# A change to a kernel

A Trainium2 kernel in raw Bass. Each change is traced through the code before it is run; then its result is given, and at the end why.

## The inputs

From the reference program:

~~~python
D_MODEL = 1024
BATCH = 1
SEQ = 256
DEPTH = 1
D_MIX = D_MODEL
D_CONV = D_MIX // 2
CONV_GROUPS = 8
D_GLA = D_MIX - D_CONV
GLA_HEADS = 4
HEAD_V = D_GLA // GLA_HEADS
HEAD_K = HEAD_V // 2
D_GLA_K = GLA_HEADS * HEAD_K
GATE_RANK = 16
GATE_NORMALIZER = 16.0
CHUNK = 64
D_FF = 2816
CONV_WIDTH = 3
EPS = 1e-6
SPLIT_SIZES = (D_CONV, D_CONV, D_CONV,
               D_GLA_K, D_GLA_K, D_GLA, D_GLA,
               GATE_RANK, GATE_RANK)
D_IN = sum(SPLIT_SIZES)
DEPTH_2 = 2
HEAD_DIM = 64
N_HEADS_TOTAL = D_MODEL // HEAD_DIM
N_HEADS_FOX = N_HEADS_TOTAL // 2
N_HEADS_SB = N_HEADS_TOTAL - N_HEADS_FOX
N_HEADS_SWA = N_HEADS_TOTAL
N_KV_SWA = max(1, N_HEADS_SWA // 8)
WINDOW = 128
Q_BLOCK = 128
ROPE_THETA = 500000.0
ROPE_DIM = HEAD_DIM // 4
D_FF_2 = ((8 * D_MODEL // 3 + 127) // 128) * 128
N_EXPERTS = 8
TOP_K = 2
D_FF_EXPERT = 7 * D_MODEL // 2
D_PLE = 256
LN_EPS = 1e-5
N_EVEN = (DEPTH_2 + 1) // 2
N_ODD = DEPTH_2 // 2
DEEPNORM_ALPHA = (2.0 * DEPTH_2) ** 0.25
def setup_inputs(seed=0):
    out = dict(first_inputs(seed))
    for name, value in second_inputs(seed + 1).items():
        if name != "x":
            out[name + "_2"] = value
    return out
def setup_inputs(seed=0):
    import zlib
    import numpy as np
    out = dict(_drawn_inputs(seed))
    spreads = {}
    factors = {'gate_bias_fwd': 3.655, 'gate_bias_bwd': 3.135, 'c_sinks_2': 7.821, 'router_b_2': 6.476}
    for name, (base, spread) in spreads.items():
        noise = np.random.default_rng([zlib.crc32(name.encode()), seed]).standard_normal(out[name].shape)
        drawn = base * np.exp(spread * noise) if base else spread * noise
        out[name] = jnp.asarray(drawn.astype(out[name].dtype))
    for name, factor in factors.items():
        out[name] = (out[name] * factor).astype(out[name].dtype)
    return out
~~~

## The kernel

This version passes the check below. Parts that the changes do not touch are left out, as marked.

~~~python
from contextlib import ExitStack
import concourse.bass as bass
from concourse import mybir
ALU = mybir.AluOpType
ACT = mybir.ActivationFunctionType
F32 = mybir.dt.float32
F32R = mybir.dt.float32r
I32 = mybir.dt.int32
U32 = mybir.dt.uint32
AX_X = mybir.AxisListType.X
P = 128
SEQ, D = 256, 1024
NT = SEQ // P
KD = D // P
NB = 512
RING = 4
# ... lines 17 to 36 left out
N_EXP, D_EXP, D_PLE = 8, 3584, 256
KE = D_EXP // P
ITEMS = N_EXP + 3
ALPHA = 4.0 ** 0.25
SB_SETS = 3
SCW = 3 * P
NEG = -1.0e30
DECAY = 1.0 / 16.0
N_STREAM = ["w_in", "w_out", "w_up", "w_down", "ab_in", "ab_out", "ffn_up", "ffn_down", "ple0", "qkv", "c_out",
            "moe", "ple1"]
def weight_plan(w):
    def wide(m, k, n0, n):
        step = min(k, CHUNK // n) if n < NB else CHUNK // NB
        return (n0, n, [(k0, min(step, k - k0), m) for k0 in range(0, k, step)])
    def project(m, k, n):
        return [wide(m, k, n0, min(NB, n - n0)) for n0 in range(0, n, NB)]
    def gated(m):
        out = []
        for n0 in range(0, D_FF, NB):
            n = min(NB, D_FF - n0)
# ... lines 57 to 66 stand in the diff
        ("ab_in", project(w["ab_in"], KD, AB_IN)), ("ab_out", project(w["ab_out"], KD, D)),
        ("ffn_up", gated(w["ffn_up"])), ("ffn_down", project(w["ffn_down"], KF, D)),
        ("ple0", ple(0)),
        ("qkv", project(w["qkv"], KD, SWA_IN)), ("c_out", project(w["c_out"], KD, D)),
        ("moe", []), ("ple1", ple(1)),
    ]
MOE_PAIRS = D_EXP // NB
# ... lines 74 to 76 left out
def build(nc, a, out, upto="end"):
    weights = dict(
        w_in=a["w_in"][0], w_out=a["w_out"][0], w_up=a["w_up"][0], w_down=a["w_down"][0],
        ab_in=a["ab_w_in_2"][0], ab_out=a["ab_w_out_2"][0], ffn_up=a["ffn_w_gate_up_2"][0],
        ffn_down=a["ffn_w_down_2"][0], qkv=a["c_w_qkv_2"][0], c_out=a["c_w_out_2"][0],
        ple_gate=[a["ple_w_gate_2"][0], a["ple_w_gate_2"][1]],
        ple_proj=[a["ple_w_proj_2"][0], a["ple_w_proj_2"][1]],
# ... lines 84 to 87 left out
    live = set(N_STREAM[:stop])
    phase, chunk0 = {}, {}
    c = b = 0
    for name, blocks in plan:
        phase[name], chunk0[name] = [], c
        for n0, n, pieces in blocks:
            phase[name].append((b, c, n0, n, pieces))
            b, c = b + 1, c + len(pieces)
    N_STATIC = c
    width = {cc + i: n * nk for bl in phase.values() for _, cc, _, n, ps in bl for i, (_, nk, _) in enumerate(ps)}
    LOOPS = {"w_in": (3, 2 * NB), "ab_in": (3, 2 * NB), "w_up": (5, NB), "ffn_up": (5, NB)}
    with ExitStack() as ctx:
        free = [-(-nc.sbuf_base // 64) * 64]
        TOP = 229344
        def nbytes(shape):
            n = 4
            for s in shape[1:]:
                n *= s
            return -(-n // 32) * 32
# ... lines 107 to 113 left out
        def layout(first, *specs):
            made = []
            for name, shape, dt in specs:
                made.append(at(name, shape, dt, first))
                first += nbytes(shape)
            return made
        sems = {}
        def S(name):
            if name not in sems:
                sems[name] = ctx.enter_context(nc.semaphore(name))
            return sems[name]
# ... lines 125 to 141 left out
        stat = sb("stat", [P, 16])
        bn = sb("bn", [P, NT, 2, 6])
# ... lines 144 to 147 left out
        at_phase = at_xt + 2 * nbytes([P, KD, SEQ])
        xt_hi, xt_lo = layout(at_xt, ("xt_hi", [P, KD, SEQ], F32R), ("xt_lo", [P, KD, SEQ], F32R))
        (junk,) = layout(at_xt, ("junk", [P, NT, D], F32))
        (p0, logd, tmp0, cum, e1, e2, e3, qk0, conv_w, gate_w, dec, ss8) = layout(
            at_phase, ("p0", [P, NT, D_IN], F32), ("logd", [P, NT, NB], F32), ("tmp0", [P, NT, NB], F32),
# ... lines 153 to 155 left out
        o_logd = at_phase + nbytes([P, NT, D_IN])
        (kout, st, lrt) = layout(
            o_logd, ("kout", [P, NT, NB], F32),
            ("st", [P, 2, 2, 2 * NT, P], F32),
            ("lrt", [2 * RANK + 1, SEQ], F32))
        (state, q_half) = layout(
            at_xt, ("state", [P, 4, 4, HEAD_V], F32), ("q_half", [P, 2, 4, SEQ], F32))
        (ht_hi, ht_lo, ug, uv, cw, cw_rows) = layout(
            at_phase, ("ht_hi", [P, KF, SEQ], F32R), ("ht_lo", [P, KF, SEQ], F32R), ("ug", [P, 4, SEQ], F32),
            ("uv", [P, 4, SEQ], F32), ("cw", [P, 3, 2 * KF], F32), ("cw_rows", [2 * KF, 3, P], F32))
        (p1, qk1, pt, stick, mask_fox, neg_head, ct, fbias, lf, cq, smx, mask_sb, keep_sb) = layout(
            at_phase, ("p1", [P, NT, AB_IN], F32), ("qk1", [P, 8, SEQ], F32), ("pt", [P, 2, SCW], F32),
# ... lines 168 to 170 left out
            ("keep_sb", [P, SCW], F32))
        (s_all,) = layout(at_xt, ("s_all", [P, N_AB, SCW], F32))
        (p2, qk2, pt2, mask_swa, kdup, rope, rtmp, smx2, sink, s_more) = layout(
            at_phase, ("p2", [P, NT, SWA_IN], F32), ("qk2", [P, 10, SEQ], F32), ("pt2", [P, 2, SCW], F32),
# ... lines 175 to 183 stand in the diff
            ("mg", [P, NB], F32), ("mh", [P, 2, NB], F32), ("rw", [P, KD, N_EXP], F32))
        (ys_hi, ys_lo, sel, selt, gslot) = layout(
            at_xt, ("ys_hi", [P, D], F32R), ("ys_lo", [P, D], F32R), ("sel", [P, NT, P], F32R),
            ("selt", [P, SEQ], F32R), ("gslot", [P, 1], F32))
        psum = ctx.enter_context(nc.psum_tensor("psum", [P, 8, NB], F32))
        acc = [[psum[:, 2 * s + t, :] for t in range(NT)] for s in range(2)]
        scr = psum[:, 4:8, :]
# ... lines 191 to 200 left out
        R_ITEM = MOE_CHUNKS // RING
        def item_width(k):
            down = MOE_UP_CHUNKS <= k < MOE_CHUNKS
            return NB * MOE_DOWN[(k - MOE_UP_CHUNKS) % len(MOE_DOWN)] if down else CHUNK
# ... lines 205 to 207 left out
        def split_loop(eng, name, body, me=None, unroll=False):
            bl = phase[name]
            if name in LOOPS and not unroll:
                trips, _ = LOOPS[name]
# ... lines 212 to 225 left out
        def wait_used(eng, c, r=0):
            eng.wait_ge(S("w_used"), RING + c + RING * r)
        def wait_evacuated(eng, bb, r=0):
            eng.wait_ge(S(f"acc_free{bb % 2}"), bb // 2 + 2 + r)
        def last_block(name):
            return phase[name][-1][0]
        def wait_phase_evacuated(eng, name):
            wait_evacuated(eng, last_block(name))
            wait_evacuated(eng, last_block(name) - 1)
        def end_chunk(name):
            _, cc, _, _, ps = phase[name][-1]
            return cc + len(ps)
        @block.sync
        def _(sp):
            for t in range(NT):
                sp.dma_start(x[:, t, :], a["x"][0, t * P:(t + 1) * P, :]).then_inc(S(f"x_landed{t}"), 16)
            def load(k, r, src, nk, n):
                sp.wait_ge(S("lo_ready"), k + 1 + RING * r)
                sp.dma_start(w_raw[:, k % RING, 0:nk * n].rearrange("p (k n) -> p k n", n=n), src)\
                  .then_inc(S(f"w_landed{k % RING}"), 16)
            def loads(name, r0=0):
                def body(blocks, r):
                    for _, cc, n0, n, ps in blocks:
                        for i, (k0, nk, m) in enumerate(ps):
                            load(cc + i, r + r0, m[k0 * P:(k0 + nk) * P, sl(ncol(name, n0, r), n)]
                                 .rearrange("(k p) n -> p k n", p=P), nk, n)
                split_loop(sp, name, body)
            for name in N_STREAM[:min(stop, 11)]:
                loads(name)
            if "moe" in live:
                def expert(e, r):
                    k = N_BEFORE_MOE
                    for j in range(MOE_PAIRS):
                        for n0 in (j * NB, D_EXP + j * NB):
                            for k0 in (0, 4):
                                load(k, r, moe_up[bass.ds(e, 1), k0 * P:(k0 + 4) * P, n0:n0 + NB]
                                     .rearrange("e (k p) n -> p (e k) n", p=P), 4, NB)
                                k += 1
                    for n0 in (0, NB):
                        k0 = 0
                        for nk in MOE_DOWN:
                            load(k, r, moe_down[bass.ds(e, 1), k0 * P:(k0 + nk) * P, n0:n0 + NB]
                                 .rearrange("e (k p) n -> p (e k) n", p=P), nk, NB)
                            k, k0 = k + 1, k0 + nk
                with sp.Fori(0, N_EXP) as i:
                    expert(i, i * R_ITEM)
                sp.wait_ge(S("routed"), 1)
                n_items = sp.value_load(route_i[0:1, 3:4], min_val=N_EXP, max_val=ITEMS)
                for j in range(ITEMS - N_EXP):
                    with sp.If(n_items > N_EXP + j):
                        e = sp.value_load(route_i[0:1, j:j + 1], min_val=0, max_val=N_EXP - 1)
                        expert(e, (N_EXP + j) * R_ITEM)
# ... lines 278 to 286 stand in the diff
            return scr[:, 2 * (c_ % 2) + i // 4, (i % 4) * P:(i % 4 + 1) * P]
        gains = [("norm_mix_pre", 0), ("norm_mix_post", 0), ("norm_ffn_pre", 0), ("norm_ffn_post", 0),
                 ("ln_mix_g_2", 0), ("ln_mix_b_2", 0), ("ln_ffn_g_2", 0), ("ln_ffn_b_2", 0),
                 ("ln_mix_g_2", 1), ("ln_mix_b_2", 1), ("ln_ffn_g_2", 1), ("ln_ffn_b_2", 1)]
        @block.gpsimd
        def _(pool):
            def one(ins):
                pool.drain()
            def gain_row(i):
# ... lines 296 to 298 left out
                pool.dma_start(gain[:, i % 2, :], a[g][l:l + 1, :].broadcast_to([P, D]))\
# ... lines 300 to 319 left out
            for src, r, cc in (("gate_up_fwd", 0, 0), ("gate_up_bwd", RANK, N_GK)):
                pool.dma_start(gate_w[r:r + RANK, cc:cc + N_GK], a[src][0]).then_inc(S("gate_w_landed"), 16)
            for src, cc in (("gate_bias_fwd", 0), ("gate_bias_bwd", N_GK)):
                pool.dma_start(gate_w[2 * RANK:2 * RANK + 1, cc:cc + N_GK], a[src]).then_inc(S("gate_w_landed"), 16)
# ... lines 324 to 331 left out
            for bb in (0, 1, 2):
                wait_evacuated(pool, bb)
# ... lines 334 to 336 left out
            one(pool.tensor_tensor(gc, gc, gv, ALU.mult))
            pool.memset(gv, 0.0)
            one(pool.memset(ya, 0.0))
            for dst, src in ((gv[1:P, :, :], gc[0:P - 1, :, :]), (gv[0:1, 1:2, :], gc[P - 1:P, 0:1, :]),
                             (ya[0:P - 1, :, :], gc[1:P, :, :]), (ya[P - 1:P, 0:1, :], gc[0:1, 1:2, :])):
                pool.dma_start(dst, src).then_inc(S("shift_landed"), 16)
            pool.wait_ge(S("shift_landed"), 64)
            for dst, tap in ((ya, 2), (gv, 0), (gc, 1)):
                for t in range(NT):
                    pool.tensor_tensor(dst[:, t, :], dst[:, t, :], conv_w[:, tap, :], ALU.mult)
            one(None)
            one(pool.tensor_tensor(gv, gv, gc, ALU.add))
            one(pool.tensor_tensor(ya, ya, gv, ALU.add))
            pool.tensor_tensor(ya, ya, p0[:, :, C_GB:C_GB + D_HALF], ALU.mult).then_inc(S("ya_ready"), 1)
# ... lines 351 to 356 stand in the diff
            if "ab_in" in live:
                for i in (4, 5):
                    gain_row(i)
                wait_phase_evacuated(pool, "w_down")
# ... lines 361 to 368 left out
                    keep(t[:, SEQ:SCW], [[1, P]], -1, -1, fill)
                keep(neg_head[:], [[1, N_AB], [0, P]], 0, -1, 0.0)
                keep(neg_head[:], [[-1, N_AB], [0, P]], 0, 1, 0.0)
                pool.drain().then_inc(S("ab_masks_ready"), 1)
# ... lines 373 to 382 stand in the diff
                pool.dma_start(rope[:], a["rope"].rearrange("c (t p) n -> p c t n", p=P)).then_inc(S("rope_landed"), 16)
                pool.dma_start(sink[:], a["c_sinks_2"].broadcast_to([P, N_SWA])).then_inc(S("sink_landed"), 16)
                one(pool.memset(mask_swa[:], 0.0))
                keep(mask_swa[:, 0:P], [[-1, P]], 0, 1, NEG)
                keep(mask_swa[:, P:SCW], [[-1, SEQ]], P, 1, NEG)
                keep(mask_swa[:, P:SCW], [[1, SEQ]], -1, -1, NEG)
                pool.drain().then_inc(S("swa_mask_ready"), 1)
            if "moe" in live:
                for i in (10, 11):
# ... lines 392 to 400 stand in the diff
            for s in range(2):
                act.sem_inc(S(f"acc_free{s}"), 1)
            def copy(o, i, func=ACT.Copy, **kw):
                return act.activation(o, i, func, **kw)
            def round_chunk(k, r, n):
                act.wait_ge(S(f"w_landed{k % RING}"), 16 * (k // RING + 1) + 16 * r)
                wait_used(act, k - RING + 1, r)
                copy(w_hi[:, k % RING, 0:n], w_raw[:, k % RING, 0:n]).then_inc(S("hi_ready"), 1)
            def round_to(c, r=0):
                while me.chunk < (c if me.looping else min(c, me.cap)):
                    round_chunk(me.chunk, r, CHUNK if me.looping else width[me.chunk])
                    me.chunk += 1
            def root(n):
                act.wait_ge(S("ms_ready"), n + 1)
                copy(stat[:, 2:4], stat[:, 0:2], ACT.Sqrt).then_inc(S("root_ready"), 1)
            def operand(m):
                for j in range(4):
                    act.wait_ge(S("t_ready"), 4 * m + j + 1)
                    copy(xt_hi[:, 4 * (j % 2):4 * (j % 2) + 4, (j // 2) * P:(j // 2 + 1) * P],
                         scr[:, j, :].rearrange("p (k n) -> p k n", n=P)).then_inc(S("xt_hi_ready"), 1)
            def evacuate(name, dst):
                def body(blocks, r):
                    for bb, cc, n0, n, ps in blocks:
                        round_to(cc + len(ps) + 2, r)
                        wait_used(act, cc + len(ps), r)
                        for t in range(NT):
                            i = copy(dst[:, t, sl(ncol(name, n0, r), n)], acc[bb % 2][t][:, 0:n])
                        i.then_inc(S(f"acc_free{bb % 2}"), 1)
# ... lines 429 to 435 left out
            def squares(name):
                for bb, cc, n0, n, ps in phase[name]:
                    round_to(cc + len(ps) + 2)
                    wait_used(act, cc + len(ps))
# ... lines 440 to 457 left out
            copy(lrt[0:2 * RANK, :], scr[0:2 * RANK, 0, 0:SEQ]).then_inc(S("lrt_ready"), 1)
            act.wait_ge(S("qk_t"), 1)
            copy(qk0[:, 0:2, :], scr[:, 1, :].rearrange("p (f n) -> p f n", n=SEQ), scale=HEAD_K ** -0.5)
            copy(qk0[:, 2:4, :], scr[:, 2, :].rearrange("p (f n) -> p f n", n=SEQ)).then_inc(S("qk0_ready"), 1)
# ... lines 462 to 474 left out
            for t in range(NT):
                act.wait_ge(S("kout_t"), t + 1)
                copy(kout[:, t, :], scr[:, 3 * t, :]).then_inc(S("kout_ready"), 1)
# ... lines 478 to 530 left out
            if "ab_in" in live:
# ... lines 532 to 535 left out
                for g in range(2):
                    for tile in range(4):
                        act.wait_ge(S("ab_t"), 4 * g + tile + 1)
                        copy(qk1[:, 2 * tile:2 * tile + 2, :], scr[:, tile, :].rearrange("p (f n) -> p f n", n=SEQ),
# ... lines 540 to 560 left out
            def up_gated(blocks, r):
                (bg, cg, n0, n, _), (bv, cv, _, _, _) = blocks
                j, nc_ = n0 // NB, n // P
                round_to(cv + 2)
                wait_used(act, cv)
                if j:
                    act.wait_ge(S("h_ready"), KP + j)
                copy(ug[:, 0:nc_, :], acc_tall(bg % 2, nc_), ACT.Silu).then_inc(S(f"acc_free{bg % 2}"), 1)
# ... lines 569 to 595 stand in the diff
                operand(7)
                evacuate("qkv", p2)
                for j in range(3):
                    act.wait_ge(S("swa_t"), j + 1)
                    nb = 4 if j < 2 else 2
                    if j < 2:
                        copy(qk2[:, 4 * j:4 * j + 4, :], scr[:, 2 * (j % 2):2 * (j % 2) + 2, :]
                             .rearrange("p b (f n) -> p (b f) n", n=SEQ), scale=DH ** -0.5)\
                            .then_inc(S("qk2_ready"), 1)
                    else:
                        copy(qk2[:, 8:10, :], scr[:, 0, :].rearrange("p (f n) -> p f n", n=SEQ))\
# ... lines 607 to 616 left out
            def take_item(n, k, r):
                act.wait_ge(S("gathered"), 3 * n + 1)
                copy(xg_hi[:], scr[:, 2:4, :].rearrange("p b (k n) -> p (b k) n", n=P)).then_inc(S("xg_hi_ready"), 1)
                rounds(k, k + 2, r)
                act.wait_ge(S("gathered"), 3 * n + 3)
                copy(selt[:], scr[:, 2, 0:SEQ])
                copy(gslot[:], scr[:, 2, SEQ:SEQ + 1]).then_inc(S("selt_ready"), 1)
            def item(i):
# ... lines 625 to 641 left out
                for n in range(2):
# ... lines 643 to 645 left out
                    wait_used(act, c0 + end, r)
                    copy(ys_hi[:, n * NB:(n + 1) * NB], psum[:, 4 + n, :], scale=gslot[:, 0:1])\
                        .then_inc(S("ys_hi_ready"), 1)
                take_item(i + 1, k, r)
# ... lines 650 to 655 stand in the diff
                n_items = act.value_load(route_i[0:1, 3:4], min_val=N_EXP, max_val=ITEMS)
                rounds(0, 2, 0)
                take_item(0, 2, 0)
                with act.Fori(0, ITEMS) as i:
                    with act.If(i < n_items):
# ... lines 661 to 664 left out
            if "ple1" in live:
                me.chunk += RING
                ple(1, 10, n_items * R_ITEM)
        @block.vector
        def _(dve):
            me = Place()
            dve.sem_inc(S("lo_ready"), RING)
            TT, STT, TS = dve.tensor_tensor, dve.scalar_tensor_tensor, dve.tensor_scalar
            used_rows = [0]
            def split_chunk(k, r, n):
                dve.wait_ge(S("hi_ready"), k + 1 + RING * r)
                TT(w_lo[:, k % RING, 0:n], w_raw[:, k % RING, 0:n], w_hi[:, k % RING, 0:n].bitcast(F32), ALU.subtract)\
                    .then_inc(S("lo_ready"), 1)
            def round_to(c, r=0):
                while me.chunk < (c if me.looping else min(c, me.cap)):
                    split_chunk(me.chunk, r, CHUNK if me.looping else width[me.chunk])
                    me.chunk += 1
            def operand(m):
                for j in range(4):
                    dve.wait_ge(S("xt_hi_ready"), 4 * m + j + 1)
                    o = (slice(None), slice(4 * (j % 2), 4 * (j % 2) + 4), slice((j // 2) * P, (j // 2 + 1) * P))
                    TT(xt_lo[o], scr[:, j, :].rearrange("p (k n) -> p k n", n=P), xt_hi[o].bitcast(F32), ALU.subtract)\
# ... lines 687 to 698 left out
            def rms_before(n, i):
# ... lines 700 to 702 left out
                for t in range(NT):
                    STT(y[:, t, :], x[:, t, :], stat[:, 4 + t:5 + t], g, ALU.mult, ALU.mult)
                    dve.drain().then_inc(S("t_source"), 1)
                dve.sem_inc(S("gain_used"), 1)
            def rms_after(n, i, name, done):
                dve.wait_ge(S("sq_ready"), 2 * (n + 1))
                TT(stat[:, 6:8], stat[:, 8:10], stat[:, 10:12], ALU.add)
# ... lines 710 to 712 left out
                for t in range(NT):
                    for bb, _, n0, w_, _ in phase[name]:
                        k = STT(y[:, t, n0:n0 + w_], acc[bb % 2][t], stat[:, 4 + t:5 + t], g[:, n0:n0 + w_], ALU.mult, ALU.mult)
                        if t == NT - 1:
                            k.then_inc(S(f"acc_free{bb % 2}"), 1)
                    dve.drain()
                    TT(x[:, t, :], x[:, t, :], y[:, t, :], ALU.add)
                    dve.drain().then_inc(S(done), 1)
                dve.sem_inc(S("gain_used"), 1)
            def add_half(h, part):
                cols = slice(h * NB, (h + 1) * NB)
                for t in range(NT):
                    k = STT(x[:, t, cols], x[:, t, cols], ALPHA, part(t), ALU.mult, ALU.add)
                dve.drain()
                for t in range(NT):
                    dve.bn_stats(bn[:, t, h, :], x[:, t, cols])
            def follow_add(name):
                for bb, cc, n0, n, ps in phase[name]:
                    round_to(cc + len(ps) + 2)
# ... lines 732 to 738 stand in the diff
                dve.drain()
                TS(stat[:, 0:2], stat[:, 9:12:2], LN_EPS, None, ALU.add)
# ... lines 741 to 747 stand in the diff
                dve.sem_inc(S("gain_used"), 2)
            def follow(name):
                def body(blocks, r):
                    for bb, cc, n0, n, ps in blocks:
                        round_to(cc + len(ps) + 2, r)
# ... lines 753 to 755 left out
            round_to(2)
# ... lines 757 to 761 left out
            STT(logd[:], psum[:, 0:2, :], 0.0, tmp0[:], ALU.min, ALU.subtract).then_inc(S("logd_ready"), 1)
# ... lines 763 to 767 left out
            for d, last in ((0, GLA_CHUNK - 1), (1, 0)):
                for f in (2 * d, 2 * d + 1):
                    v = chunks(cum[:])[:, f, :, :]
                    i = TT(chunks(e3[:])[:, f, :, :], v[:, :, last:last + 1].broadcast_to([P, 4, GLA_CHUNK]), v, ALU.subtract)
# ... lines 772 to 777 left out
            for n, (e, q) in enumerate(((e1, 0), (e2, 2), (e3, 2))):
# ... lines 779 to 791 left out
            for step in range(3):
                for g in range(4):
                    src, dst = (step, step + 1) if g < 2 else (3 - step, 2 - step)
# ... lines 795 to 800 left out
            dve.sem_inc(S("state_ready"), 1)
            dve.sem_inc(S("e2_free"), 1)
# ... lines 803 to 805 left out
            TS(ss8[:, 0, :], ss8[:, 2, :], 1.0 / HEAD_V, RMS_EPS, ALU.mult, ALU.add).then_inc(S("o_ms"), 1)
# ... lines 807 to 829 left out
            def up_conv(blocks, r):
                (bg, cg, n0, n, _), (bv, cv, _, _, _) = blocks
                j, nc_ = n0 // NB, n // P
                def outer_taps(h, u, bb):
# ... lines 834 to 840 left out
                    dve.sem_inc(S(f"acc_free{bb % 2}"), 1)
                round_to(cv + 2)
                outer_taps(0, ug, bg)
                dve.sem_inc(S("gate_conv"), 1)
# ... lines 845 to 850 left out
            def split_h(q, j, nc_):
                dve.wait_ge(S("ht_hi_ready"), q + 1)
                o = (slice(None), slice(4 * j, 4 * j + nc_))
                TT(ht_lo[o], uv[:, 0:nc_, :], ht_hi[o].bitcast(F32), ALU.subtract).then_inc(S("ht_ready"), 1)
# ... lines 855 to 901 left out
            if "ab_in" in live:
# ... lines 903 to 918 left out
                wide = lambda m: m[:].unsqueeze(1).broadcast_to([P, 2, SCW])
                def softplus(g):
# ... lines 921 to 924 left out
                    TT(s_, s_, wide(keep_sb), ALU.mult)
                    dve.drain().then_inc(S("sb_sp"), 1)
                def masked_exponents(g):
                    dve.wait_ge(S("sb_exponent"), g + 1)
                    TT(stick[:, g % SB_SETS], sb_banks(g), wide(mask_sb), ALU.add)
# ... lines 930 to 943 left out
                dve.sem_inc(S("t_source"), NT)
            if "ab_out" in live:
                operand(4)
                follow_add("ab_out")
                layer_norm(4, 4)
            def up_gated(blocks, r):
                (bg, cg, n0, n, _), (bv, cv, _, _, _) = blocks
                j, nc_ = n0 // NB, n // P
                round_to(cv + (cv - cg) + 2)
                wait_evacuated(dve, bg)
                wait_used(dve, cv + (cv - cg))
                dve.drain()
# ... lines 956 to 982 stand in the diff
                dve.sem_inc(S("ple_x"), 1)
            if "qkv" in live:
                dve.sem_inc(S("t_source"), NT)
                operand(7)
# ... lines 987 to 992 left out
                for t in range(NT):
                    cs = [rope[:, k, t, :].unsqueeze(1).broadcast_to([P, 18, ROPE_HALF]) for k in range(2)]
                    for k, (v, f) in enumerate(((x1, 0), (x2, 1), (x2, 0), (x1, 1))):
                        TT(rt[k][:, t], v[:, t], cs[f], ALU.mult)
                dve.drain()
                TT(x1, rt[0], rt[1], ALU.subtract)
                TT(x2, rt[2], rt[3], ALU.add)
# ... lines 1000 to 1010 left out
                dve.sem_inc(S("t_source"), NT)
# ... lines 1012 to 1026 left out
            def take_item(n, k, r):
                dve.wait_ge(S("gathered"), 3 * n + 2)
                dve.tensor_copy(xg_lo[:], scr[:, 0:2, :].rearrange("p b (k n) -> p (b k) n", n=P)).then_inc(S("xg_ready"), 1)
                splits(k, k + 2, r)
            def item(i):
                c0, r = N_BEFORE_MOE, i * R_ITEM
                for j in range(MOE_PAIRS):
# ... lines 1034 to 1040 left out
                    TT(mh[:, j % 2, :], mg[:], psum[:, 2 * (j % 2) + 1, :], ALU.mult).then_inc(S("mh_ready"), 1)
# ... lines 1042 to 1047 left out
                for n in range(2):
# ... lines 1049 to 1052 left out
                    o = slice(n * NB, (n + 1) * NB)
                    STT(ys_lo[:, o], psum[:, 4 + n, :], gslot[:, 0:1], ys_hi[:, o].bitcast(F32), ALU.mult, ALU.subtract)\
                        .then_inc(S("ys_ready"), 1)
                for t in range(NT):
                    dve.wait_ge(S("scattered"), 2 * i + t + 1)
                    TT(y[:, t, :], y[:, t, :], psum[:, 2 * t:2 * t + 2, :].rearrange("p b n -> p (b n)"), ALU.add)\
                        .then_inc(S("y_added"), 1)
                take_item(i + 1, k, r)
                dve.drain()
            def lo_h(i, j):
                dve.wait_ge(S("mh_hi_ready"), MOE_PAIRS * i + j + 1)
                TT(mh_lo[:, 4 * j:4 * j + 4, :], psum[:, 6 + j % 2, :].rearrange("p (k n) -> p k n", n=P),
                   mh_hi[:, 4 * j:4 * j + 4, :].bitcast(F32), ALU.subtract).then_inc(S("mh_split"), 1)
# ... lines 1066 to 1071 left out
            cnt, over, over_before, pick, tmp8, eid8, one8 = (row8(k) for k in range(7))
            eidf = route[:, 226:230]
            cur = route[:, 230:234]
            idxf = route[:, 234:250].rearrange("p (t e) -> p t e", e=8)
            if "moe" in live:
# ... lines 1077 to 1089 stand in the diff
                for t in range(NT):
                    dve.max(top8[:, t, :], logits[:, t, :])
                dve.drain()
                TT(gap.unsqueeze(2), top8[:, :, 1:2], top8[:, :, 0:1], ALU.subtract)
# ... lines 1094 to 1102 left out
                TT(selm, hot1, hot2, ALU.add)
                dve.drain().then_inc(S("chosen"), 1)
                dve.wait_ge(S("top_exp"), 1)
                TS(g2, gap_e, 1.0, None, ALU.add)
# ... lines 1107 to 1109 left out
                TT(g2, g1, gap_e, ALU.mult)
                dve.drain()
                for hot, g in ((hot1, g1), (hot2, g2)):
                    TT(hot, hot, g.unsqueeze(2).broadcast_to([P, NT, N_EXP]), ALU.mult)
                dve.drain()
                TT(comb, hot1, hot2, ALU.add)
                dve.wait_ge(S("ranks"), 1)
                TS(rank1, scr[:, 1, 0:NT * N_EXP].rearrange("p (t e) -> p t e", e=N_EXP), 1.0, None, ALU.add)
                dve.tensor_copy(cnt, scr[:, 1, 16:24])
                dve.drain()
                TT(rank1, rank1, selm, ALU.mult)
                TS(over, cnt, float(P), None, ALU.is_gt)
# ... lines 1122 to 1124 left out
                TS(sc[:, :, 0:N_EXP], rank1, -1.0, None, ALU.add)
                dve.tensor_copy(cc_[:, :, 0:N_EXP], comb)
                dve.drain()
                TT(over_before, over_before, over, ALU.subtract)
                dve.reduce_sum(eidf[:, 3:4], over, AX_X)
                dve.drain()
                TS(eidf[:, 3:4], eidf[:, 3:4], float(N_EXP), None, ALU.add)
                for k in range(ITEMS - N_EXP):
                    TS(pick, over_before, float(k), None, ALU.is_equal)
                    dve.drain()
                    TT(pick, pick, over, ALU.mult)
                    dve.drain()
                    TT(tmp8, pick, eid8, ALU.mult)
                    dve.drain()
                    dve.reduce_sum(eidf[:, k:k + 1], tmp8, AX_X)
                    for src, dst in ((rank1, sc), (comb, cc_)):
                        TT(hot1, src, pick.unsqueeze(1).broadcast_to([P, NT, N_EXP]), ALU.mult)
# ... lines 1142 to 1144 left out
                    TS(sc[:, :, N_EXP + k], sc[:, :, N_EXP + k], -1.0 - P, None, ALU.add)
# ... lines 1146 to 1148 left out
                n_items = dve.value_load(route_i[0:1, 3:4], min_val=N_EXP, max_val=ITEMS)
                select(0)
                splits(0, 2, 0)
                take_item(0, 2, 0)
                with dve.Fori(0, ITEMS) as i:
                    with dve.If(i < n_items):
# ... lines 1155 to 1170 stand in the diff
            mm = pe.matmul
            def products(bl, r, hi, lo, r4=None, used=None):
                bb, cc, n0, n, ps = bl
                ra = 0 if r4 is not None else r
                rc = r if r4 is None else r4
                pe.wait_ge(S(f"acc_free{bb % 2}"), bb // 2 + 1 + ra)
                kmax = ps[-1][0] + ps[-1][1] - 1
                for i, (k0, nk, _) in enumerate(ps):
                    slot = (cc + i) % RING
                    pe.wait_ge(S("lo_ready"), RING + cc + i + 1 + RING * rc)
                    if used:
                        used(k0)
                    for kk in range(nk):
                        k = k0 + kk
                        wh = w_hi[:, slot, kk * n:(kk + 1) * n]
                        wl = w_lo[:, slot, kk * n:(kk + 1) * n]
                        for t in range(NT):
                            o = acc[bb % 2][t][:, 0:n]
                            mm(o, hi(k, t), wh, start=(k == 0), stop=False)
                            mm(o, hi(k, t), wl, start=False, stop=False)
                            m = mm(o, lo(k, t), wh, start=False, stop=(k == kmax))
                    m.then_inc(S("w_used"), 1)
            def products_t(bl, r):
                bb, cc, n0, n, ps = bl
                pe.wait_ge(S(f"acc_free{bb % 2}"), bb // 2 + 1 + r)
                for i, (k0, nk, _) in enumerate(ps):
                    slot = (cc + i) % RING
                    pe.wait_ge(S("lo_ready"), RING + cc + i + 1 + RING * r)
# ... lines 1199 to 1209 left out
            xh = lambda k, t: xt_hi[:, k, t * P:(t + 1) * P]
            xl = lambda k, t: xt_lo[:, k, t * P:(t + 1) * P]
            hh = lambda k, t: ht_hi[:, k, t * P:(t + 1) * P]
            hl = lambda k, t: ht_lo[:, k, t * P:(t + 1) * P]
            def turn(o, i):
                return pe.transpose(o, i, ident[:])
# ... lines 1216 to 1409 left out
                weigh(1)
                exponents(3)
                weigh(2)
                weigh(3)
# ... lines 1414 to 1437 stand in the diff
                operand(7, x)
                project("qkv", xh, xl)
                pe.wait_ge(S("rotated"), 1)
                for j in range(3):
                    if j == 2:
                        pe.wait_ge(S("qk2_ready"), 1)
                    for f in range(4 if j < 2 else 2):
                        for t in range(NT):
                            src = p2[:, t, (4 * j + f) * P:(4 * j + f + 1) * P] if j < 2 else \
                                kdup[:, t, f, :, :].rearrange("p u n -> p (u n)")
                            o = (f % 2) * SEQ + t * P
                            i = turn(scr[:, (2 * j if j < 2 else 0) + f // 2, o:o + P], src)
# ... lines 1450 to 1456 left out
            if "c_out" in live:
                operand(8, y)
                project("c_out", xh, xl)
            def gather(part, b0):
                for k in range(KD):
# ... lines 1462 to 1472 left out
            def item(i):
                c0, r = N_BEFORE_MOE, i * R_ITEM
                pe.wait_ge(S("xg_ready"), i + 1)
                def chunk(k, o, hi, lo, k0, nk, first, last):
                    pe.wait_ge(S("lo_ready"), RING + c0 + k + 1 + RING * r)
# ... lines 1478 to 1494 left out
                for j in range(MOE_PAIRS):
                    if j >= 2:
                        pe.wait_ge(S("mh_ready"), MOE_PAIRS * i + j - 1)
                    else:
                        pe.wait_ge(S("y_added"), 2 * i + j + 1)
                    for h in range(2):
                        for u in range(2):
                            chunk(4 * j + 2 * h + u, psum[:, 2 * (j % 2) + h, :], xg_hi, xg_lo, 4 * u, 4, 0, KD - 1)
# ... lines 1503 to 1516 left out
                for t in range(NT):
                    for n in range(2):
                        for q, part in enumerate((ys_hi, ys_lo)):
                            m = mm(psum[:, 2 * t + n, :], selt[:, t * P:(t + 1) * P], part[:, n * NB:(n + 1) * NB],
# ... lines 1521 to 1525 left out
            if "moe" in live:
                operand(9, x)
                pe.wait_ge(S("rw_landed"), 16)
                for t in range(NT):
                    for k in range(KD):
                        for q, part in enumerate((xt_hi, xt_lo)):
# ... lines 1532 to 1537 stand in the diff
                mm(scr[:, 1, 8:16], ones[:], sm(0), start=True, stop=False)
                mm(scr[:, 1, 8:16], tri_excl[:], sm(1), start=False, stop=True)
                mm(scr[:, 1, 16:24], ones[:], sm(0), start=True, stop=False)
                mm(scr[:, 1, 16:24], ones[:], sm(1), start=False, stop=True).then_inc(S("ranks"), 1)
# ... lines 1542 to 1547 stand in the diff
                with pe.Fori(0, ITEMS) as i:
                    with pe.If(i < n_items):
                        item(i)
                    pe.end_ifs()
            if "ple1" in live:
                ple(1, 10, n_items * R_ITEM)
_INS = ["x", "norm_mix_pre", "norm_mix_post", "norm_ffn_pre", "norm_ffn_post", "w_in", "conv_a", "gate_up_fwd",
        "gate_bias_fwd", "gate_up_bwd", "gate_bias_bwd", "gla_head_norm", "w_out", "w_up", "conv_ffn", "w_down",
        "p_2", "ln_mix_g_2", "ln_mix_b_2", "ln_ffn_g_2", "ln_ffn_b_2", "ab_w_in_2", "ab_b_f_2", "ab_w_out_2",
        "c_w_qkv_2", "c_sinks_2", "c_w_out_2", "ffn_w_gate_up_2", "ffn_w_down_2", "router_w_2", "router_b_2",
        "moe_w_gate_up_2", "moe_w_down_2", "ple_w_gate_2", "ple_w_proj_2"]
UPTO = "end"
def kernel(**inputs):
# ... lines 1561 to 1573 left out
    out = nc.dram_tensor("out", (1, SEQ, D), F32, kind="ExternalOutput").ap()
# ... lines 1575 to 1577 left out
~~~

## The check

Each version is built for the chip and then run in the instruction-level simulator with its race detector on. The run must end, and the outputs must be finite and agree with the reference within bounds. A version can fail by a data race, a semaphore race, a deadlock, NaN or inf, wrong values, a read of memory that it has not written, or a refusal by the build. The simulator fills memory that was never written with NaN and refuses most reads of bytes that still belong to an earlier tile.

## Change 1, to the kernel above

~~~diff
--- before.py
+++ after.py
@@ -57,10 +57,8 @@
             out += [wide(m, KD, n0, n), wide(m, KD, D_FF + n0, n)]
         return out
     def ple(i):
-        out = []
-        for n0 in range(0, D, NB):
-            out += [wide(w["ple_gate"][i], KD, n0, NB), wide(w["ple_proj"][i], D_PLE // P, n0, NB)]
-        return out
+        return [wide(w["ple_proj"][i], D_PLE // P, n0, NB) for n0 in range(0, D, NB)] + \
+            [wide(w["ple_gate"][i], KD, n0, NB) for n0 in range(0, D, NB)]
     return [
         ("w_in", project(w["w_in"], KD, D_IN)), ("w_out", project(w["w_out"], KD, D)),
         ("w_up", gated(w["w_up"])), ("w_down", project(w["w_down"], KF, D)),
@@ -175,9 +173,10 @@
             ("mask_swa", [P, SCW], F32), ("kdup", [P, NT, N_KV, 2, DH], F32),
             ("rope", [P, 2, NT, ROPE_HALF], F32), ("rtmp", [P, 4, NT, 18 * ROPE_HALF], F32),
             ("smx2", [P, 2, 6, NT, 8], F32), ("sink", [P, N_SWA], F32), ("s_more", [P, N_AB, SCW], F32))
-        (pn, ppt_hi, ppt_lo, sig) = layout(
-            at_phase, ("pn", [P, NT, D_PLE], F32), ("ppt_hi", [P, 2, SEQ], F32R), ("ppt_lo", [P, 2, SEQ], F32R),
-            ("sig", [P, NT, NB], F32))
+        (pn, ppt_hi, ppt_lo) = layout(
+            TOP - 3 * nbytes([P, NT, D_PLE]), ("pn", [P, NT, D_PLE], F32), ("ppt_hi", [P, 2, SEQ], F32R),
+            ("ppt_lo", [P, 2, SEQ], F32R))
+        (sig, p_out) = layout(at_phase, ("sig", [P, 2, NT, NB], F32), ("p_out", [P, NT, D], F32))
         (xn_hi, xn_lo, xg_hi, xg_lo, mh_hi, mh_lo, mg, mh, rw) = layout(
             at_phase, ("xn_hi", [P, NT, D], F32R), ("xn_lo", [P, NT, D], F32R), ("xg_hi", [P, KD, P], F32R),
             ("xg_lo", [P, KD, P], F32R), ("mh_hi", [P, KE, P], F32R), ("mh_lo", [P, KE, P], F32R),
@@ -278,9 +277,11 @@
                     sp.end_ifs()
                 if "ple1" in live:
                     loads("ple1", n_items * R_ITEM)
-            sp.wait_ge(S("x_done"), 1)
-            sp.dma_start(out[0].rearrange("(t p) n -> p t n", p=P), x[:]).then_inc(S("out_landed"), 16)
-            sp.wait_ge(S("out_landed"), 16)
+            for q in range(2):
+                sp.wait_ge(S("ple_added"), 3 + q)
+                sp.dma_start(out[0, :, q * NB:(q + 1) * NB].rearrange("(t p) n -> p t n", p=P), x[:, :, q * NB:(q + 1) * NB])\
+                  .then_inc(S("out_landed"), 16)
+            sp.wait_ge(S("out_landed"), 32)
         def kv_place(g, c_):
             order = [[(0, 0), (1, 0), (0, 2), (1, 2), (2, 2), (3, 2)], [(0, 1), (1, 1), (2, 3), (3, 3), (2, 1), (3, 1)]]
             i = order[c_ % 2].index((g, c_))
@@ -351,6 +352,7 @@
             if "w_up" in live:
                 pool.wait_ge(S("t_source"), 2 * NT)
                 pool.dma_start(cw_rows[:], a["conv_ffn"][0].rearrange("j (k p) -> k j p", p=P)).then_inc(S("cw_landed"), 16)
+                pool.dma_start(pn[:], a["p_2"][0, 0].rearrange("(t p) n -> p t n", p=P)).then_inc(S("p_landed"), 16)
             gain_row(2)
             if "w_up" in live:
                 gain_row(3)
@@ -373,10 +375,9 @@
             if "ffn_up" in live:
                 for i in (6, 7):
                     gain_row(i)
-            if "ple0" in live:
-                wait_phase_evacuated(pool, "ffn_down")
-                pool.dma_start(pn[:], a["p_2"][0, 0].rearrange("(t p) n -> p t n", p=P)).then_inc(S("p_landed"), 16)
             if "qkv" in live:
+                pool.wait_ge(S("p_t"), 1)
+                pool.dma_start(pn[:], a["p_2"][1, 0].rearrange("(t p) n -> p t n", p=P)).then_inc(S("p_landed"), 16)
                 for i in (8, 9):
                     gain_row(i)
                 pool.wait_ge(S("ple_x"), 1)
@@ -392,9 +393,6 @@
                     gain_row(i)
                 wait_phase_evacuated(pool, "c_out")
                 pool.dma_start(rw[:], a["router_w_2"][0].rearrange("(k p) e -> p k e", p=P)).then_inc(S("rw_landed"), 16)
-            if "ple1" in live:
-                pool.wait_ge(S("moe_x"), 1)
-                pool.dma_start(pn[:], a["p_2"][1, 0].rearrange("(t p) n -> p t n", p=P)).then_inc(S("p_landed"), 16)
         @block.scalar
         def _(act):
             me = Place()
@@ -569,27 +567,31 @@
                 round_to(cv + (cv - cg) + 2)
                 act.wait_ge(S("h_ready"), KP + j + 1)
                 copy(ht_hi[:, 4 * j:4 * j + nc_, :], uv[:, 0:nc_, :]).then_inc(S("ht_hi_ready"), 1)
+            def round_p(i):
+                act.wait_ge(S("p_t"), i + 1)
+                copy(ppt_hi[:], scr[:, 3, :].rearrange("p (k n) -> p k n", n=SEQ)).then_inc(S("ppt_hi_ready"), 1)
             if "ffn_up" in live:
                 operand(5)
+                round_p(0)
                 split_loop(act, "ffn_up", up_gated, me, unroll=True)
             if "ffn_down" in live:
                 pace("ffn_down")
                 root(5)
             def ple(i, m, r=0):
+                blocks = phase[f"ple{i}"]
+                round_to(blocks[0][1] + RING, r)
+                for bb, cc, n0, n, ps in blocks[0:2]:
+                    wait_used(act, cc + len(ps), r)
+                    for t in range(NT):
+                        j = copy(p_out[:, t, n0:n0 + n], acc[bb % 2][t])
+                    j.then_inc(S(f"acc_free{bb % 2}"), 1)
                 operand(m)
-                act.wait_ge(S("p_t"), i + 1)
-                copy(ppt_hi[:], scr[:, 0, :].rearrange("p (k n) -> p k n", n=SEQ)).then_inc(S("ppt_hi_ready"), 1)
-                name = f"ple{i}"
-                for q in range(2):
-                    (bg, cg, _, _, _), (bp, cp, _, _, psp) = phase[name][2 * q:2 * q + 2]
-                    round_to(cp + 1, r)
-                    wait_used(act, cp, r)
-                    if q or i:
-                        act.wait_ge(S("ple_added"), 2 * i + q)
+                for q, (bb, cc, n0, n, ps) in enumerate(blocks[2:4]):
+                    round_to(cc + len(ps) + 2, r)
+                    wait_used(act, cc + len(ps), r)
                     for t in range(NT):
-                        j = copy(sig[:, t, :], acc[bg % 2][t], ACT.Sigmoid)
-                    j.then_inc(S(f"acc_free{bg % 2}"), 1)
-                    round_to(cp + 3, r)
+                        copy(sig[:, q, t, :], acc[bb % 2][t], ACT.Sigmoid).then_inc(S("sig_ready"), 1)
+                    act.drain().then_inc(S(f"acc_free{bb % 2}"), 1)
             if "ple0" in live:
                 ple(0, 6)
             if "qkv" in live:
@@ -650,6 +652,7 @@
             if "moe" in live:
                 operand(9)
                 copy(xn_hi[:], x[:]).then_inc(S("xn_hi_ready"), 1)
+                round_p(1)
                 act.wait_ge(S("top_gap"), 1)
                 copy(route[:, 142:144], route[:, 140:142], ACT.Exp).then_inc(S("top_exp"), 1)
                 act.wait_ge(S("routed"), 1)
@@ -732,7 +735,7 @@
                     wait_used(dve, cc + len(ps))
                     add_half(n0 // NB, lambda t: acc[bb % 2][t])
                     dve.sem_inc(S(f"acc_free{bb % 2}"), 1)
-            def layer_norm(n, i):
+            def layer_norm(n, i, src=x):
                 dve.drain()
                 for t in range(NT):
                     dve.bn_aggr(stat[:, 8 + 2 * t:10 + 2 * t], bn[:, t, :, :])
@@ -741,7 +744,7 @@
                 inverse_root(n)
                 g, b_ = row(i), row(i + 1)
                 for t in range(NT):
-                    STT(x[:, t, :], x[:, t, :], stat[:, 8 + 2 * t:9 + 2 * t], g, ALU.subtract, ALU.mult)
+                    STT(x[:, t, :], src[:, t, :], stat[:, 8 + 2 * t:9 + 2 * t], g, ALU.subtract, ALU.mult)
                     dve.drain()
                     STT(x[:, t, :], x[:, t, :], stat[:, 4 + t:5 + t], b_, ALU.mult, ALU.add)
                     dve.drain().then_inc(S("t_source"), 1)
@@ -956,27 +959,28 @@
                 TT(uv[:, 0:nc_, :], ug[:, 0:nc_, :], acc_tall(bv % 2, nc_), ALU.mult).then_inc(S(f"acc_free{bv % 2}"), 1)
                 dve.drain().then_inc(S("h_ready"), 1)
                 split_h(KP + j, j, nc_)
+            def split_p(i):
+                dve.wait_ge(S("ppt_hi_ready"), i + 1)
+                TT(ppt_lo[:], scr[:, 3, :].rearrange("p (k n) -> p k n", n=SEQ), ppt_hi[:].bitcast(F32), ALU.subtract)\
+                    .then_inc(S("ppt_ready"), 1)
             if "ffn_up" in live:
                 operand(5)
+                split_p(0)
                 split_loop(dve, "ffn_up", up_gated, me, unroll=True)
             if "ffn_down" in live:
                 follow_add("ffn_down")
                 layer_norm(5, 6)
             def ple(i, m, r=0):
+                blocks = phase[f"ple{i}"]
+                round_to(blocks[0][1] + RING, r)
                 operand(m)
-                dve.wait_ge(S("ppt_hi_ready"), i + 1)
-                TT(ppt_lo[:], scr[:, 0, :].rearrange("p (k n) -> p k n", n=SEQ), ppt_hi[:].bitcast(F32), ALU.subtract)\
-                    .then_inc(S("ppt_ready"), 1)
-                for q in range(2):
-                    (bg, cg, n0, _, _), (bp, cp, _, _, psp) = phase[f"ple{i}"][2 * q:2 * q + 2]
-                    round_to(cp + 3, r)
-                    wait_evacuated(dve, bg)
-                    wait_used(dve, cp + 1, r)
+                for q, (bb, cc, n0, n, ps) in enumerate(blocks[2:4]):
+                    round_to(cc + len(ps) + 2, r)
                     for t in range(NT):
-                        j = TT(sig[:, t, :], sig[:, t, :], acc[bp % 2][t], ALU.mult)
-                    j.then_inc(S(f"acc_free{bp % 2}"), 1)
-                    dve.drain()
-                    TT(x[:, :, n0:n0 + NB], x[:, :, n0:n0 + NB], sig[:], ALU.add)
+                        dve.wait_ge(S("sig_ready"), 4 * i + 2 * q + t + 1)
+                        TT(sig[:, q, t, :], sig[:, q, t, :], p_out[:, t, n0:n0 + n], ALU.mult)
+                        dve.drain()
+                        TT(x[:, t, n0:n0 + n], x[:, t, n0:n0 + n], sig[:, q, t, :], ALU.add)
                     dve.drain().then_inc(S("ple_added"), 1)
             if "ple0" in live:
                 ple(0, 6)
@@ -1077,13 +1081,14 @@
                 operand(9)
                 dve.wait_ge(S("xn_hi_ready"), 1)
                 TT(xn_lo[:], x[:], xn_hi[:].bitcast(F32), ALU.subtract)
-                dve.memset(y[:], 0.0)
+                TS(y[:], x[:], ALPHA, None, ALU.mult)
                 dve.memset(slotc[:, NT * ITEMS:], 0.0)
                 dve.sem_inc(S("y_added"), 2)
                 dve.memset(one8, 1.0)
                 dve.tensor_copy(eid8, slot_row[:, 0:N_EXP])
                 dve.wait_ge(S("logits"), 1)
                 dve.wait_ge(S("rb_landed"), 16)
+                split_p(1)
                 TT(logits, scr[:, 0, 0:NT * N_EXP].rearrange("p (t e) -> p t e", e=N_EXP),
                    rb_row[:].unsqueeze(1).broadcast_to([P, NT, N_EXP]), ALU.add)
                 dve.drain()
@@ -1155,16 +1160,14 @@
                         item(i)
                     dve.end_ifs()
                 me.cap = N_STATIC
-                dve.sem_inc(S("moe_x"), 1)
-                for h in range(2):
-                    add_half(h, lambda t: y[:, t, h * NB:(h + 1) * NB])
-                layer_norm(7, 10)
+                for t in range(NT):
+                    for h in range(2):
+                        dve.bn_stats(bn[:, t, h, :], y[:, t, h * NB:(h + 1) * NB])
+                layer_norm(7, 10, y)
             if "ple1" in live:
                 r = n_items * R_ITEM
                 me.chunk += RING
                 ple(1, 10, r)
-            dve.drain()
-            dve.sem_inc(S("x_done"), 1)
         @block.tensor
         def _(pe):
             pe.sem_inc(S("w_used"), RING)
@@ -1414,24 +1417,26 @@
             if "ab_out" in live:
                 operand(4, y)
                 project("ab_out", xh, xl)
+            def turn_p(i):
+                pe.wait_ge(S("p_landed"), 16 * (i + 1))
+                for k in range(2):
+                    for t in range(NT):
+                        j = turn(scr[:, 3, k * SEQ + t * P:k * SEQ + (t + 1) * P], pn[:, t, k * P:(k + 1) * P])
+                j.then_inc(S("p_t"), 1)
             if "ffn_up" in live:
                 operand(5, x)
+                turn_p(0)
                 split_loop(pe, "ffn_up", up)
             if "ffn_down" in live:
                 project("ffn_down", hh, hl, lambda k0: pe.wait_ge(S("ht_ready"), KP + k0 // 4 + 1))
             def ple(i, m, r=0):
+                ph = lambda k, t: ppt_hi[:, k, t * P:(t + 1) * P]
+                pl = lambda k, t: ppt_lo[:, k, t * P:(t + 1) * P]
+                for q in range(2):
+                    products(phase[f"ple{i}"][q], 0, ph, pl, r4=r)
                 operand(m, x)
-                pe.wait_ge(S("p_landed"), 16 * (i + 1))
-                for k in range(2):
-                    for t in range(NT):
-                        j = turn(scr[:, 0, k * SEQ + t * P:k * SEQ + (t + 1) * P], pn[:, t, k * P:(k + 1) * P])
-                j.then_inc(S("p_t"), 1)
-                for q in range(4):
-                    if q == 1:
-                        pe.wait_ge(S("ppt_ready"), i + 1)
-                    hi, lo = (xh, xl) if q % 2 == 0 else (lambda k, t: ppt_hi[:, k, t * P:(t + 1) * P],
-                                                         lambda k, t: ppt_lo[:, k, t * P:(t + 1) * P])
-                    products(phase[f"ple{i}"][q], 0, hi, lo, r4=r)
+                for q in range(2):
+                    products(phase[f"ple{i}"][2 + q], 0, xh, xl, r4=r)
             if "ple0" in live:
                 ple(0, 6)
             if "qkv" in live:
@@ -1532,6 +1537,7 @@
                             m = mm(scr[:, 0, t * N_EXP:(t + 1) * N_EXP], part[:, k, t * P:(t + 1) * P].bitcast(F32), rw[:, k, :],
                                    start=(k == 0 and q == 0), stop=(k == KD - 1 and q == 1))
                 m.then_inc(S("logits"), 1)
+                turn_p(1)
                 pe.wait_ge(S("chosen"), 1)
                 sm = lambda t: route[:, 80 + 8 * t:88 + 8 * t]
                 mm(scr[:, 1, 0:8], tri_excl[:], sm(0), start=True, stop=True)
@@ -1542,6 +1548,7 @@
                 pe.wait_ge(S("routed"), 1)
                 n_items = pe.value_load(route_i[0:1, 3:4], min_val=N_EXP, max_val=ITEMS)
                 pe.wait_ge(S("sel_ready"), 1)
+                pe.wait_ge(S("ppt_ready"), 2)
                 gather(xn_hi, 6)
                 gather(xn_lo, 4)
                 turn_sel(0)
~~~

### Trace

1. The hunks in diff order.
- Plan: `ple` blocks become proj0, proj1, gate0, gate1, with chunks c, c+1, c+2..3, c+4..5.
- Layout: `pn`, `ppt_hi`, `ppt_lo` move to the 6144 bytes below TOP. `sig` gets a q dimension, and `p_out` is new at `at_phase`.
- SP: two output DMAs on `ple_added` 3 and 4, and `out_landed` 32.
- Pool: the first `pn` load moves to w_up and the second to qkv after `p_t` 1. The `moe_x` wait goes.
- ACT: `round_p` from scr bank 3, `ple` evacuates proj to `p_out` before `operand`, and `sig_ready` is new.
- DVE: `split_p`, a new `ple`, `y` seeded with ALPHA*x, `layer_norm(..., y)`, and `x_done` and `moe_x` go.
- PE: `turn_p`, proj products ahead of `operand(m, x)`, and `ppt_ready` 2 before the gather.

2. Plan and ring in ple0. Does any engine starve? A proj chunk has nk=2, width 1024. ACT and DVE first run `round_to(blocks[0][1] + RING)`, which takes them up to chunk c+3. Chunk c+3 needs w_used ≥ c+4, so chunk c-1 must be used, and that is the end of ffn_down. PE then uses c and c+1. At q=0 both engines go to c+6, and c+4 and c+5 need c and c+1 used. At q=1 they go to c+8, and c+6 and c+7 need gate0 used, whose chunks are already split. No cycle.

3. New addresses. `pn`, `ppt_hi` and `ppt_lo` are 2*256*4 = 2048 bytes each, from 223200 to 229344. MoE buffers sum to 16384+8192+28672+2048+4096+256 = 59648 bytes from `at_phase`. The base of `at_phase` and the AB layout are partly left out, so the gap cannot be formed. No overlap is shown.

4. Bank 7 (`scr[:, 3]`) in `turn_p(0)`. Do readers from `operand(5)` still hold it? PE's `operand` is left out, but `project("qkv", xh, xl)` follows an `operand` with no other wait for xt_lo. It must therefore wait for DVE's last subtraction, which is also the last read of bank 7. After the transposes ACT copies on `p_t`, and DVE subtracts on `ppt_hi_ready`. The next writer is operand(6), whose source comes from DVE later.

5. PE in ple0 has no `ppt_ready` wait. Is `ppt_lo` ready? `project("ffn_down", ...)` waits on `ht_ready` increments that DVE makes after `split_p(0)`, with drains in `up_gated` between. DVE is strict FIFO, and it waited for ACT's `ppt_hi`. Ordered.

6. `pn` reload: `pool.wait_ge(S("p_t"), 1)` follows the transposes, and p_landed runs 16 then 32, with PE past 16 first. `ppt_hi` is rewritten on `p_t` 2, which PE signals after the ple0 products. `ppt_ready` 2 precedes the gather into bank 7.

7. `sig` and `p_out`. ple0's p_out lies over ht_hi, whose last PE reads precede the w_used that ACT waits on. DVE waits for 4i+2q+t+1, giving 1..4 and 5..8, against one increment per copy. ACT wrote p_out earlier on its own FIFO. Evacuation of qkv into p2 waits through t_ready on DVE's later `t_source`. In ple1, p_out covers xn_lo, read only by earlier PE gathers.

8. Output and norm. DVE makes ple_added 1, 2 in ple0 and 3, 4 in ple1, so each SP wait has one meaning. The DMA of columns 0..511 is disjoint from the q=1 add. `y` holds ALPHA*x plus the expert sum, so statistics over y and `STT(x, src=y)` match the old `add_half`. Each item closes with a drain.

9. The moved products in ple1. Before the change, PE ran `operand(10, x)` first, which needs DVE's `t_source` from `layer_norm(7, ...)`, issued after all expert additions. That ordering no longer precedes the first products. What do they write? `acc` covers banks 0..3. What was there? The last item scatters to `psum[:, 2 * t + n, :]`, banks 0..3, and DVE reads them with `TT(y[:, t, :], y[:, t, :], psum[:, 2 * t:2 * t + 2, :]...)`, then `y_added`.

10. Does the acc_free wait cover those reads? MoE has no blocks in the plan, and the printed item lines touch y_added and mh_ready rather than acc_free. With `ra = 0` the proj0 wait is bb//2+1, met once c_out is evacuated. The only y_added waits printed are at the start of the next item (`2 * i + j + 1`), and after the last item none runs.

11. Could lo_ready cover them? PE waits for RING+cc+1+RING*r, the split of ple1 chunk 0. The start is `splits(0, 2, 0)` and `take_item(0, 2, 0)`, which splits 2 and 3, so four chunks are ahead. Afterwards `me.chunk += RING` confirms four. So at the last item's end `take_item(i + 1, k, r)` has k = MOE_CHUNKS+2 and splits ple1 chunks 2 and 3 only. Chunks 0 and 1 are split earlier. Between the y additions and take_item, and from the `ys_lo` STT to those additions, the printed lines hold no split. Both splits thus precede the additions in DVE's queue, and the proj blocks need just chunks 0 and 1.

12. Could the next gather cover them? It writes banks 4..7. Its visible handshakes include xg_hi_ready from ACT and xg_ready, the latter waited only at an item's start. `gather`, `turn_sel` and the lines after the scatter are partly left out. A y_added wait there would be needless in the old program, since the next item's start has it. None is printed.

13. Consequence: PE may write banks 0..3 with `start=True` while DVE still reads the last scatter there. The Trainium skill's PSUM page says TensorE writing and VectorE reading one bank and quadrant at once is a collision with no arbitration.

14. Other ple1 waits: the acc_free counts of the 4 blocks take no r, and the w_used values carry r consistently. Prefetched proj chunks are split at full CHUNK width, where the upper half is an older load already in the slot, finite and unused.

15. Weighing: the ring, `sig`, `pn` and output changes hold. The fault met first is the unordered reuse of banks 0..3 by ple1's projection products against DVE's last expert additions. Only a wait in an unseen PE line would undo it. The forecast is a data race.

Verdict before the run: it fails with a data race (chance of passing: 20 in 100).

### Result

The version failed with a data race.

~~~text
PsumBankConflict: PSUM bank conflict (core 0): PE WRITE(psum) and the earlier DVE READ(psum) both use PSUM bank 2, partitions 0-31, and nothing orders them: the earlier instruction is DVE instruction #1122 and engine PE is only synchronized with DVE instructions through #1120.
Prior Instruction I-4503 : DVE TensorTensor wait:S[scattered]>=R[DVE_tmp_4496] out=[dt.float32@y_53_set+1024:[[2048, 128], [1, 1024]]] in=[dt.float32@y_53_set+1024:[[2048, 128], [1, 1024]], dt.float32@psum_set+1024:[[4096, 128], [1, 1024]]] op=AluOpType.add  update:S[y_added]++1
Current Instruction I-8411 :  PE Matmult wait:S[lo_ready]>=R[PE_tmp_8408] out=[dt.float32@psum_set+1024:[[4096, 128], [1, 512]]] in=[dt.float32r@w_hi_50_set+2048:[[8192, 128], [1, 512]], dt.float32r@ppt_hi_122_set:[[512, 128], [1, 128]]] start_tensor_calc=True stop_tensor_calc=False tile_size=(128, 128) tile_position=(0, 0) 
~~~

## Trying a fix

Steps 9, 10 and 13 found it. DVE #1122 at psum_set+1024 is the t = 1 addition into `y`; I-8411 is a projection product with `ppt_hi` writing that bank, with DVE known only through #1120. PE must wait for all 2 * n_items + 2 counts of `y_added`.

~~~diff
--- before.py
+++ after.py
@@ -1558,4 +1558,5 @@
                     pe.end_ifs()
             if "ple1" in live:
+                pe.wait_ge(S("y_added"), n_items * 2 + 2)
                 ple(1, 10, n_items * R_ITEM)
 _INS = ["x", "norm_mix_pre", "norm_mix_post", "norm_ffn_pre", "norm_ffn_post", "w_in", "conv_a", "gate_up_fwd",
~~~

DVE starts `y_added` at 2 and adds 2 per executed item, so the wait is met exactly by the last item's second addition, which frees banks 0 to 3. Those additions need only scatters that PE has already issued, so no cycle arises. The wait adds one register expression of a kind used elsewhere. The remaining risk is a later fault in the `ple1` tail or the split output that the first stop hid. Chance of passing: 82 in 100.

The patched version passed the check.

The run confirms that the `y_added` wait orders both last additions before `ple1`'s products, with no fault behind it in the simulator; the patched version was not run on a chip. It cures the fault, since the additions raise `y_added` in queue order. It orders no more than the first projection block needs: that block writes only banks 2 and 3, which the t = 1 addition frees at the full count of `2 * n_items + 2`, and only the second block, on banks 0 and 1, could do with `2 * n_items + 1`.

## Why change 1 failed

Two engines may not touch one PSUM bank and quadrant at once: by the Trainium skill's PSUM page, a TensorE write and a VectorE read there collide without arbitration, giving an error and wrong data. Before the change the products followed `operand(m, x)`, which depends on data that `layer_norm(7, 10)` finishes after the additions; PE's wait inside `operand` is left out. A chip would be exposed whenever the two overlap (not run).

The trace in hindsight. The forecast was right, and by the real cause. Steps 9 to 11 decided it, and they hold: the moved products, `acc_free` that does not cover the expert reads, and `lo_ready` met by splits made before the additions.

Steps 10 to 12 rested partly on left-out lines: the splits inside the item, and PE's `gather` and the lines after the scatter. The message settles these doubts, since it finds the last order between PE and DVE short of the read. Step 3's gap at `at_phase`, step 4's reading of PE's `operand`, and step 14's full-width splits also leaned on unseen lines. The patched version adds only the one wait and passes, so none of these fails in the simulator.

To carry over. When products are moved ahead of an operand step, list what that step's waits also ordered. For each PSUM bank the products write, find the wait that covers its last reader from the previous phase, including the last trip of a loop whose check sits at the start of the next trip.
